# A change to a kernel

A Trainium2 kernel in Tile for eight cores. Each change is traced through the code before it is run; then its result is given, and at the end why.

## The inputs

From the reference program:

~~~python
D_MODEL = 1024
BATCH = 1
SEQ = 512
DEPTH = 1
GRID_W = 64
CTX_LEN = 256
N_ADA = 6
HG_HEADS = 8
HG_DK = 128
HG_DV = 128
HG_CHUNK = 64
CONV_CH = 1024
CONV_K = 31
ATT_HEADS = 8
ATT_KV_HEADS = 4
ATT_GROUP = ATT_HEADS // ATT_KV_HEADS
HEAD_DIM = 128
ROPE_THETA = 10000.0
Q_BLOCK = 128
PEER_HEADS = 8
PEER_NKEYS = 128
PEER_EXPERTS = PEER_NKEYS * PEER_NKEYS
PEER_DQ = 256
PEER_TOPK = 16
PEER_BLOCK = 128
N_BRANCH = 3
EPS = 1e-6
ALPHA = (2 * DEPTH) ** 0.25
BETA = (8 * DEPTH) ** -0.25
IN_SPLITS = (
    ('hg_q', HG_HEADS * HG_DK),
    ('hg_f_fwd', HG_HEADS * HG_DK),
    ('hg_f_bwd', HG_HEADS * HG_DK),
    ('hg_i', HG_HEADS * HG_DV),
    ('hg_g', HG_HEADS * HG_DV),
    ('conv_glu', 2 * CONV_CH),
    ('att_q', ATT_HEADS * HEAD_DIM),
    ('att_k', ATT_KV_HEADS * HEAD_DIM),
    ('att_v', ATT_KV_HEADS * HEAD_DIM),
    ('merge_gate', N_BRANCH * D_MODEL),
)
IN_WIDTH = sum(w for _, w in IN_SPLITS)
_first_inputs = setup_float32
~~~

The reference program's inputs, by name, type and shape, before any split over the cores:

~~~text
x: bfloat16 [1, 512, 1024]
c: bfloat16 [1, 1024]
ctx: bfloat16 [1, 256, 1024]
c_ctx: bfloat16 [1024]
w_ada: bfloat16 [1, 1024, 6144]
b_ada: bfloat16 [1, 6144]
w_in: bfloat16 [1, 1024, 12288]
hg_lb_logits: bfloat16 [1, 2, 1024]
hg_norm_g: bfloat16 [1, 128]
w_hg_o: bfloat16 [1, 1024, 1024]
conv_dw: bfloat16 [1, 31, 1024]
conv_b: bfloat16 [1, 1024]
conv_ln_g: bfloat16 [1, 1024]
conv_ln_b: bfloat16 [1, 1024]
w_conv_o: bfloat16 [1, 1024, 1024]
att_qn_g: bfloat16 [1, 128]
att_kn_g: bfloat16 [1, 128]
w_att_o: bfloat16 [1, 1024, 1024]
w_out: bfloat16 [1, 1024, 1024]
ln1_g: bfloat16 [1, 1024]
ln1_b: bfloat16 [1, 1024]
peer_wq: bfloat16 [1, 1024, 2048]
peer_k1: bfloat16 [1, 128, 128]
peer_k2: bfloat16 [1, 128, 128]
peer_u: bfloat16 [1, 16384, 1024]
peer_v: bfloat16 [1, 16384, 1024]
ln2_g: bfloat16 [1, 1024]
ln2_b: bfloat16 [1, 1024]
~~~

## The kernel

This version passes the check below. Parts that the changes do not touch are left out, as marked.

~~~python
import numpy as np
import ml_dtypes
from concourse import mybir
import concourse.bass as bass
from concourse.masks import make_identity
from concourse.kernels.custom_comms.mesh import tile_mesh_allgather_device, tile_mesh_alltoall_device
BF = mybir.dt.bfloat16
F32 = mybir.dt.float32
U32 = mybir.dt.uint32
A = mybir.AluOpType
AF = mybir.ActivationFunctionType
AX = mybir.AxisListType
EX = ("core_a", "core_b", "hbm")
GROUPS = [list(range(8))]
EPS = 1e-6
ALPHA = 2.0 ** 0.25
TINY = float(np.finfo(np.float32).tiny)
def input_shard_spec():
    return {"peer_u": (None, EX, None), "peer_v": (None, EX, None)}
def _bf(a):
    return np.ascontiguousarray(a).astype(ml_dtypes.bfloat16)
def _level_masks():
    s = np.arange(128)[:, None]
    t = np.arange(128)[None, :]
    out = [(s == t)]
    for lv in range(7):
        n = 1 << lv
        out.append((s // (2 * n) == t // (2 * n)) & (s // n != t // n))
    return _bf(np.stack(out, 1).astype(np.float32))
def _rope_tables():
    t = np.arange(512)
    inv = 10000.0 ** (-np.arange(32, dtype=np.float64) / 32)
    ang = np.concatenate([(t // 64)[:, None] * inv, (t % 64)[:, None] * inv], -1)
    cos = np.repeat(np.cos(ang), 2, axis=-1)
    sin = np.repeat(np.sin(ang), 2, axis=-1)
    sin[:, 0::2] *= -1
    f = lambda a: np.ascontiguousarray(a.reshape(4, 128, 128).transpose(1, 0, 2)).astype(np.float32)
    return f(cos), f(sin)
def _select_rows():
    p, c, m = np.ogrid[:128, :4, :64]
    return _bf(((p % 16 == m // 4) & (m % 4 == c)).astype(np.float32))
def _quarter_mean():
    p = np.arange(64)
    return ((p[:, None] // 4 == p[None, :] // 4) * 0.25).astype(np.float32)
def _iota_tokens():
    return _bf(np.broadcast_to(np.arange(128, dtype=np.float32)[None, :, None], (128, 128, 8)))
def kernel(tc, ins, outs):
    nc = tc.nc
    V, S, P, T, Q = nc.vector, nc.scalar, nc.gpsimd, nc.tensor, nc.sync
    from contextlib import ExitStack
    est = ExitStack()
    cp = est.enter_context(tc.sbuf_pool(name="consts", bufs=1))
    big = est.enter_context(tc.sbuf_pool(name="big", bufs=1))
    ps = est.enter_context(tc.psum_pool(name="ps", bufs=1))
    def bt(kb, shape, dt, name, bufs=1):
        return big.tile(shape, dt, name=name, tag=name, offset=int(kb * 1024), bufs=bufs)
    def pt(tag, shape, dt=F32, bufs=1):
        return ps.tile(shape, dt, name=tag, tag=tag, bufs=bufs)
    def ag(out, src, stream=None):
        tile_mesh_allgather_device(tc, out, src, "R p f -> S p R f", replica_groups=GROUPS, stream=stream)
    ring = [0]
    def mm_tile():
        ring[0] += 1
        return one_tile() if ring[0] % 3 else fill_tile()
    def one_tile():
        return pt("mm", [128, 512], F32, 2)
    def fill_tile(dt=F32):
        return ps.tile([128, 1024 if dt == BF else 512], dt, name="fill", tag="fill", bufs=1)
    def tr_tile(dt=BF):
        return ps.tile([128, 1024 if dt == BF else 512], dt, name="tr", tag="tr", bufs=2)
    def after(a, b):
        tc.add_manual_dep(a.ins, b.ins.name, mybir.DependencyInfo(mybir.DependencyClass.Sync, mybir.DependencyReason.DATA))
    def sc_tile():
        return pt("sc", [128, 512], F32, 2)
    pid = Q.partition_id()
    rr = Q.snap(pid)
    kv = Q.snap(pid // 2)
    r0 = Q.snap(pid * 128)
    t0 = Q.snap(pid * 64)
    c0 = Q.snap(pid // 2 * 256)
    k0 = Q.snap(pid % 2 * 4)
    idb = cp.tile([128, 128], BF, name="idb")
    idf = cp.tile([128, 128], F32, name="idf")
    make_identity(nc, idf[:])
    V.tensor_copy(idb[:], idf[:])
    mhalf = cp.tile([128, 64], F32, name="mhalf")
    V.memset(mhalf[:], -0.5)
    onesb = cp.tile([128, 128], BF, name="onesb")
    V.memset(onesb[:], 1.0)
    wj = [cp.tile([128, 8, 128], BF, name=f"wj{j}") for j in range(3)]
    adaB = cp.tile([128, 8, 4], F32, name="adaB")
    cols1 = cp.tile([128, 16], F32, name="cols1")
    cols2 = cp.tile([128, 35], F32, name="cols2")
    k1T = cp.tile([128, 128], BF, name="k1T")
    k2T = cp.tile([128, 128], BF, name="k2T")
    selr = cp.tile([128, 4, 64], BF, name="selr")
    qmean = cp.tile([64, 64], F32, name="qmean")
    epsc = cp.tile([128, 1], F32, name="epsc")
    V.memset(epsc[:], EPS)
    iot16 = cp.tile([128, 16], BF, name="iot16")
    xl = cp.tile([64, 1024], BF, name="xl")
    thg = [cp.tile([128, 512], BF, name=f"thg{j}") for j in range(3)]
    p1 = tc.sbuf_pool(name="p1", bufs=1)
    w1 = p1.__enter__()
    rowsc = w1.tile([16, 128], BF, name="rowsc")
    rows1 = w1.tile([16, 128], BF, name="rows1")
    rows2 = w1.tile([35, 128], BF, name="rows2")
    def rows_bcast(dst, cols, n, m=128):
        for j in range(n):
            T.transpose(dst[0:m, j * 128:(j + 1) * 128], cols[:, j:j + 1].to_broadcast([128, m]), idf[:])
    def rsqrt(dst, src, n, parts=128):
        P.tensor_tensor(dst, src, mhalf[0:parts, 0:n], A.pow)
    xn = bt(0, [128, 6, 1024], BF, "xn")
    dg = bt(32, [128, 31, 128], BF, "dg")
    xT = bt(44, [128, 8, 768], BF, "xT")
    wtok = bt(56, [128, 8, 4, 128], BF, "wtok")
    wsec = {n: bt(64 + 2 * i, [128, 8, 128], BF, "w_" + n) for i, n in enumerate(("ff", "fb", "q", "g", "ca", "cg"))}
    for n, kb in (("m0", 40), ("m1", 42)):
        wsec[n] = bt(kb, [128, 8, 128], BF, "w_" + n)
    wsec["m2"] = bt(24, [128, 8, 128], BF, "w_m2")
    wa = bt(82, [128, 6, 8, 128], BF, "wa")
    sl = lambda ap: ap.rearrange("(k p) -> k p", p=128)
    S.dma_start(out=rowsc[0:8, :], in_=sl(ins["c"][0]))
    S.dma_start(out=rowsc[8:16, :], in_=sl(ins["c_ctx"][:]))
    wada = ins["w_ada"][0].rearrange("(k p) (j n) -> p j k n", p=128, n=1024)
    def load_ada(j):
        return Q.dma_start(out=wa[:, j, :, :], in_=wada[:, j, :, bass.ds(r0, 128)])
    cr = ins["ctx"][0].rearrange("(a p) d -> p a d", p=128)
    xr = ins["x"][0].rearrange("(a p) d -> p a d", p=128)
    S.dma_start(out=xn[:, 0:2, 0:512], in_=cr[:, :, 0:512])
    adaR = bt(140, [128, 8, 16], F32, "adaR")
    ada1 = bt(140.5, [128, 16], F32, "ada1")
    abias = bt(140.75, [128, 2, 2, 2, 2], F32, "abias")
    rowsb = bt(141, [10, 128], BF, "rowsb")
    colsb = bt(141.5, [128, 10], F32, "colsb")
    wa01 = wa[:, 0:2].rearrange("p j k n -> p j (k n)").rearrange("p j (k n) -> p j k n", n=256)
    for j in range(2):
        Q.dma_start(out=wa01[:, j], in_=wada[:, j, bass.ds(k0, 4), bass.ds(c0, 256)])
    bada = ins["b_ada"][0].rearrange("(j n) -> j n", n=1024)
    for j in range(2):
        Q.dma_start(out=rowsb[6 + 2 * j:8 + 2 * j, :], in_=bada[j, bass.ds(c0, 256)].rearrange("(b n) -> b n", b=2))
    Q.dma_start(out=rowsb[0:6, :], in_=bada[:, bass.ds(r0, 128)])
    S.dma_start(out=rows1[0:8, :], in_=sl(ins["ln1_g"][0]))
    S.dma_start(out=rows1[8:16, :], in_=sl(ins["ln1_b"][0]))
    S.dma_start(out=xn[:, 2:6, 0:512], in_=xr[:, :, 0:512])
    Q.dma_start(out=rows2[0:31, :], in_=ins["conv_dw"][0][:, bass.ds(r0, 128)])
    Q.dma_start(out=rows2[31:32, :], in_=ins["conv_b"][:, bass.ds(r0, 128)])
    Q.dma_start(out=rows2[32:33, :], in_=ins["conv_ln_g"][:, bass.ds(r0, 128)])
    Q.dma_start(out=rows2[33:34, :], in_=ins["conv_ln_b"][:, bass.ds(r0, 128)])
    S.dma_start(out=rows2[34:35, :], in_=ins["hg_norm_g"][0:1, :])
    ET = mybir.EngineType
    man = tc.manual_schedule(engines={ET.PE, ET.DVE, ET.Activation})
    man.__enter__()
    tp = tr_tile()
    T.transpose(tp[:, 0:16], rowsc[:], idb[0:16, 0:16])
    colsc = w1.tile([128, 16], F32, name="colsc")
    V.tensor_copy(colsc[:], tp[:, 0:16])
    csig = w1.tile([128, 16], F32, name="csig")
    S.activation(csig[:], colsc[:], AF.Sigmoid)
    cT = w1.tile([128, 8, 2], BF, name="cT")
    for i in range(2):
        V.tensor_tensor(cT[:, :, i], csig[:, 8 * i:8 * i + 8], colsc[:, 8 * i:8 * i + 8], A.mult)
    tp = tr_tile()
    T.transpose(tp[:, 0:10], rowsb[:], idb[0:10, 0:10])
    V.tensor_copy(colsb[:], tp[:, 0:10])
    for b in range(2):
        for j in range(2):
            V.tensor_scalar(abias[:, b, :, j, :], colsb[:, 6 + 2 * j + b:7 + 2 * j + b].unsqueeze(2).to_broadcast([128, 2, 2]), float(j), 0.5, A.add, A.mult)
    bcol = w1.tile([128, 6], F32, name="bcol")
    V.tensor_copy(bcol[:, 2:6], colsb[:, 2:6])
    V.tensor_scalar(bcol[:, 4:5], bcol[:, 4:5], 1.0, None, A.add)
    pa = mm_tile()
    pav = pa[:, 0:16].rearrange("p (b h j c) -> p b h j c", b=2, h=2, j=2)
    cTh = cT[:].rearrange("p (h k) c -> p h k c", h=2)
    for j in range(2):
        for b in range(2):
            for k in range(4):
                T.matmul(pav[:, b, :, j, :], wa01[:, j, k, 128 * b:128 * b + 128], cTh[:, :, k, :], start=k == 0, stop=k == 3)
    ada1_done = V.tensor_tensor(ada1[:], pa[:, 0:16], abias[:].rearrange("p b h j c -> p (b h j c)"), A.add)
    tile_mesh_allgather_device(tc, adaR[:], ada1[:], "R p f -> S p R f", replica_groups=GROUPS)
    adaA = w1.tile([128, 8, 4], F32, name="adaA")
    adv = adaR[:].rearrange("p (s h) (b g f) -> p s h b g f", h=2, b=2, g=2)
    V.tensor_tensor(adaA[:].rearrange("p (s b) f -> p s b f", b=2), adv[:, :, 0, :, 0, :], adv[:, :, 1, :, 1, :], A.add)
    tp = tr_tile()
    T.transpose(tp[:, 0:16], rows1[:], idb[0:16, 0:16])
    V.tensor_copy(cols1[:], tp[:, 0:16])
    def hold(**kw):
        after(Q.dma_start(**kw), ada1_done)
    hold(out=xn[:, 0:2, 512:1024], in_=cr[:, :, 512:1024])
    hold(out=xn[:, 2:6, 512:1024], in_=xr[:, :, 512:1024])
    win = ins["w_in"][0].rearrange("(k p) (c n) -> p k c n", p=128, n=128)
    def load_in(dst, blk):
        after(Q.dma_start(out=dst, in_=win[:, :, bass.ds(blk, 1), :].rearrange("p k c n -> p k (c n)")), ada1_done)
    load_in(wsec["ff"][:], rr + 8)
    load_in(wsec["fb"][:], rr + 16)
    load_in(wsec["q"][:], rr)
    load_in(wtok[:, :, 0, :], rr + 24)
    load_in(wtok[:, :, 1, :], kv + 68)
    load_in(wtok[:, :, 2, :], kv + 64)
    load_in(wtok[:, :, 3, :], rr + 56)
    masks = bt(117, [128, 8, 128], BF, "masks")
    hold(out=masks[:], in_=nc.inline_tensor(_level_masks(), name="lvmask")[:])
    cosT = bt(128, [128, 4, 128], F32, "cosT")
    sinT = bt(130, [128, 4, 128], F32, "sinT")
    c_np, s_np = _rope_tables()
    gq = w1.tile([128, 128], BF, name="gq")
    gk = w1.tile([128, 128], BF, name="gk")
    hold(out=cosT[:], in_=nc.inline_tensor(c_np, name="ropec")[:])
    hold(out=sinT[:], in_=nc.inline_tensor(s_np, name="ropes")[:])
    hold(out=gq[:], in_=ins["att_qn_g"][0:1, :].to_broadcast([128, 128]))
    hold(out=gk[:], in_=ins["att_kn_g"][0:1, :].to_broadcast([128, 128]))
    load_in(wsec["cg"][:], rr + 48)
    load_in(wsec["ca"][:], rr + 40)
    for j in range(2, 6):
        after(load_ada(j), ada1_done)
    load_in(wsec["g"][:], rr + 32)
    kn = w1.tile([128, 2, 128], BF, name="kn")
    hold(out=kn[:, 0, :], in_=ins["peer_k1"][0])
    hold(out=kn[:, 1, :], in_=ins["peer_k2"][0])
    for j in range(3):
        load_in(wsec[f"m{j}"][:], rr + (72 + 8 * j))
    for j, n in enumerate(("w_hg_o", "w_conv_o", "w_att_o")):
        hold(out=wj[j][:], in_=ins[n][0].rearrange("(k p) n -> p k n", p=128)[:, :, bass.ds(r0, 128)])
    hold(out=xl[:], in_=ins["x"][0][bass.ds(t0, 64), :])
    hold(out=selr[:], in_=nc.inline_tensor(_select_rows(), name="selrows")[:])
    hold(out=qmean[:], in_=nc.inline_tensor(_quarter_mean(), name="qmeanm")[:])
    hold(out=iot16[:], in_=nc.inline_tensor(_bf(np.tile(np.arange(16, dtype=np.float32), (128, 1))), name="iota16")[:])
    wout = bt(96, [128, 8, 1024], BF, "wout")
    wor = ins["w_out"][0].rearrange("(k p) n -> p k n", p=128)
    def wout_load():
        for i in range(2):
            hold(out=wout[:, 4 * i:4 * i + 4, :], in_=wor[:, 4 * i:4 * i + 4, :])
    wqr = ins["peer_wq"][0].rearrange("(k p) n -> p k n", p=128)
    wqk = {}
    def wq_load(*ks, gate=None):
        for k in ks:
            wqk[k] = bt(64 + 4 * k, [128, 2048], BF, f"wqk{k}")
            after(Q.dma_start(out=wqk[k][:], in_=wqr[:, k, :]), gate or ada1_done)
    wq_load(3)
    xparts = ((1, slice(0, 256)), (0, slice(256, 768)))
    coef = lambda k, c: (adaA[:, k, 2 + c:3 + c], adaA[:, k, c:c + 1])
    def mod(eng, dst, src, k, c):
        sc_, sh_ = coef(k, c)
        if eng is S:
            S.activation(dst, src, AF.Identity, bias=sh_, scale=sc_)
        else:
            eng.tensor_scalar(dst, src, sc_, sh_, A.mult, A.add)
    xtp = {}
    def x_tr(k):
        xtp[k] = tr_tile() if k % 4 < 2 else ps.tile([128, 1024], BF, name="mm", tag="mm", bufs=2)
        for a in range(6):
            T.transpose(xtp[k][:, a * 128:(a + 1) * 128], xn[:, a, k * 128:(k + 1) * 128], idb[:])
    for k in range(8):
        x_tr(k)
        for c, sl_ in xparts[::-1]:
            mod(S if k % 2 else V, xT[:, k, sl_], xtp[k][:, sl_], k, c)
    tp = tr_tile()
    T.transpose(tp[:, 0:35], rows2[:], idb[0:35, 0:35])
    V.tensor_copy(cols2[:], tp[:, 0:35])
    V.tensor_scalar(cols2[:, 32:35], cols2[:, 32:35], 0.5, None, A.mult)
    cdw = w1.tile([128, 31], F32, name="cdw")
    V.tensor_scalar(cdw[:], cols2[:, 0:31], 0.5, None, A.mult)
    dgi = [0]
    def dgs(n):
        for i in range(dgi[0], min(31, dgi[0] + n)):
            V.tensor_scalar(dg[:, i, :], idb[:], cdw[:, i:i + 1], None, A.mult)
        dgi[0] = min(31, dgi[0] + n)
    def dgs_act(n):
        for i in range(dgi[0], min(31, dgi[0] + n)):
            S.activation(dg[:, i, :], idb[:], AF.Copy, scale=cdw[:, i:i + 1])
        dgi[0] = min(31, dgi[0] + n)
    def feat(w, o, ks, ctx=False):
        lo, n = (0, 256) if ctx else (256, 512)
        for k in ks:
            T.matmul(o[:, 0:n], w[:, k, :], xT[:, k, lo:lo + n], start=k == 0, stop=k == 7)
    FF = [bt(120 + 3 * i, [128, 768], F32, n) for i, n in enumerate(("Ff", "Fb"))]
    KK = [w1.tile([128, 768], BF, name=n) for n in ("Kf", "Kb")]
    TT = {}
    def tprod(lv, d):
        src = TT[lv - 1, d] if lv else FF[d][:, 256:768]
        if lv >= 8:
            return
        v2 = src.rearrange("p (n two) -> p n two", two=2)
        t2 = w1.tile([128, 512 >> (lv + 1)], F32, name=f"T{d}_{lv}")
        V.tensor_tensor(t2[:], v2[:, :, 0], v2[:, :, 1], A.mult)
        TT[lv, d] = t2[:]
    def forget_post(d, o, ctx):
        lo, m = (0, 256) if ctx else (256, 512)
        S.activation(KK[d][:, lo:lo + m], o[:, 0:m], AF.Sigmoid, scale=-1.0)
        S.activation(FF[d][:, lo:lo + m], o[:, 0:m], AF.Sigmoid)
        V.tensor_scalar(FF[d][:, lo:lo + m], FF[d][:, lo:lo + m], TINY, None, A.max)
    all8 = range(8)
    o1 = mm_tile()
    feat(wsec["ff"], o1, all8)
    dgs(12)
    forget_post(0, o1, False)
    o2 = mm_tile()
    feat(wsec["fb"], o2, all8)
    tprod(0, 0)
    dgs(6)
    forget_post(1, o2, False)
    o3 = mm_tile()
    feat(wsec["q"], o3, all8)
    kd = w1.tile([128, 512], BF, name="kd", tag="b512", bufs=3)
    V.tensor_tensor(kd[:], KK[0][:, 256:768], KK[1][:, 256:768], A.add)
    tprod(0, 1)
    qsg = w1.tile([128, 512], F32, name="qsg", tag="f512", bufs=3)
    qs = w1.tile([128, 512], BF, name="qs")
    S.activation(qsg[:], o3[:], AF.Sigmoid)
    o4 = mm_tile()
    feat(wsec["ff"], o4, all8, True)
    V.tensor_tensor(qs[:], qsg[:], o3[:], A.mult)
    Qd = [bt(126 + i, [128, 512], BF, n) for i, n in enumerate(("Qf", "Qb"))]
    for d in range(2):
        V.tensor_tensor(Qd[d][:], qs[:], FF[d][:, 256:768], A.mult)
    forget_post(0, o4, True)
    o5 = mm_tile()
    feat(wsec["fb"], o5, all8, True)
    forget_post(1, o5, True)
    wq_load(0)
    vv = w1.tile([128, 6, 256], BF, name="vv")
    vi, va = vv[:, :, 0:128], vv[:, :, 128:256]
    QK = bt(0, [128, 10, 128], F32, "QK")
    r1 = bt(5, [128, 8, 128], F32, "r1")
    r2 = bt(9, [128, 8, 128], F32, "r2")
    QR = bt(13, [128, 10, 128], BF, "QR")
    CG = bt(16, [128, 8, 128], F32, "CG")
    SG = bt(20, [128, 8, 128], F32, "SG")
    ss = w1.tile([128, 20], F32, name="ss")
    junk = w1.tile([128, 128], BF, name="junk")
    fills, posts = [], []
    def add_fill(pe, post=None):
        fills.append((pe, post))
    def run_fill(n):
        for _ in range(n):
            if fills:
                pe, post = fills.pop(0)
                pe()
                if post:
                    posts.append(post)
    def run_posts():
        todo = posts[:]
        posts.clear()
        for p_ in todo:
            p_()
    def tok_item(a):
        box = {}
        n = 384 if a < 2 else 512
        def half(ks):
            if 0 in ks:
                box["o"] = mm_tile()
            for k in ks:
                T.matmul(box["o"][:, 0:n], xT[:, k, a * 128:(a + 1) * 128], wtok[:, k, 0:n // 128, :].rearrange("p c n -> p (c n)"), start=k == 0, stop=k == 7)
        def post():
            o = box["o"]
            if a < 2:
                V.tensor_copy(QK[:, 8 + a, :], o[:, 256:384])
            else:
                V.tensor_copy(QK[:, 0:8, :].rearrange("p (c a) n -> p c a n", c=2)[:, ::-1, a - 2, :], o[:, 256:512].rearrange("p (c n) -> p c n", c=2))
            S.copy(vv[:, a, :], o[:, 0:256])
            for i in (8 + a,) if a < 2 else (a + 2, a - 2):
                S.activation(junk[:], QK[:, i, :], AF.Square, accum_out=ss[:, i:i + 1])
        add_fill(lambda: half(range(4)))
        add_fill(lambda: half(range(4, 8)), post)
    def feat_item(name, post):
        box = {}
        def half(ks):
            if 0 in ks:
                box["o"] = one_tile() if name == "g" else mm_tile()
            feat(wsec[name], box["o"], ks)
        add_fill(lambda: half(range(4)))
        add_fill(lambda: half(range(4, 8)), lambda: post(box["o"]))
    ch = lambda t, c: t[:, c * 128:(c + 1) * 128]
    cth = w1.tile([128, 512], F32, name="cth", tag="f512", bufs=3)
    ub = w1.tile([128, 542], BF, name="ub")
    V.memset(ub[:], 0.0)
    gth = w1.tile([128, 512], BF, name="gth", tag="b512", bufs=3)
    sg = w1.tile([128, 512], F32, name="sg", tag="f512", bufs=3)
    uc = w1.tile([128, 512], BF, name="uc")
    ucs = w1.tile([128, 512], BF, name="ucs", tag="b512", bufs=3)
    gk2 = w1.tile([128, 128], F32, name="gk2")
    ada2 = w1.tile([128, 4], F32, name="ada2")
    def g_post(o):
        S.activation(gth[:], o[:], AF.Tanh, scale=0.5)
        V.scalar_tensor_tensor(sg[:], gth[:], 1.0, o[:], A.add, A.mult)
    def cg_post(o):
        S.activation(cth[:], o[:], AF.Tanh, scale=0.5)
    def ca_post(o):
        V.scalar_tensor_tensor(ub[:, 15:527], cth[:], 1.0, o[:], A.add, A.mult)
    cbox = {}
    def taps(i0, i1):
        if i0 == 0:
            cbox["o"] = fill_tile()
        for i in range(i0, i1):
            T.matmul(cbox["o"][:], dg[:, i, :], ub[:, i:i + 512], start=i == 0, stop=i == 30)
    def taps_post():
        S.activation(uc[:], cbox["o"][:], AF.Identity, bias=cols2[:, 31:32])
        S.activation(ucs[:], cbox["o"][:], AF.Square, bias=cols2[:, 31:32])
    abox = {}
    def ada_pe():
        pb = tr_tile(F32)
        abox["o"] = pb
        for j in range(2, 6):
            for k in range(8):
                T.matmul(pb[:, 2 * j:2 * j + 2], wa[:, j, k, :], cT[:, k, :], start=k == 0, stop=k == 7)
    def ada_post():
        V.tensor_tensor(ada2[:], abox["o"][:, 4:12].rearrange("p (j s) -> p j s", s=2)[:, :, 0], bcol[:, 2:6], A.add)
        tile_mesh_allgather_device(tc, adaB[:], ada2[:], "R p f -> S p R f", replica_groups=GROUPS)
    kbox = {}
    def kn_pe():
        kbox["o"] = tr_tile()
        for i in range(2):
            T.transpose(kbox["o"][:, i * 128:(i + 1) * 128], kn[:, i, :], idb[:])
    def kn_post():
        V.tensor_copy(k1T[:], kbox["o"][:, 0:128])
        V.tensor_copy(k2T[:], kbox["o"][:, 128:256])
# ... lines 417 to 425 left out
    one1 = w1.tile([128, 256], F32, name="one1")
    V.memset(one1[:], 1.0)
    EE = [w1.tile([128, 256], F32, name=n) for n in ("Ef", "Eb")]
# ... lines 429 to 432 left out
    def ctx_scan(d):
        if d == 0:
            V.tensor_tensor_scan(rv(EE[0][:, 0:255]), rv(FF[0][:, 1:256]), one1[:, 0:255], 1.0, A.mult, A.mult)
        else:
            V.tensor_tensor_scan(EE[1][:, 1:256], FF[1][:, 0:255], one1[:, 0:255], 1.0, A.mult, A.mult)
        V.tensor_tensor(KK[d][:, 0:256], KK[d][:, 0:256], EE[d][:], A.mult)
    kts = []
    def ctx_tr():
        for d in range(2):
            tp = tr_tile()
            for a in range(2):
                T.transpose(tp[:, a * 128:(a + 1) * 128], KK[d][:, a * 128:(a + 1) * 128], idb[:])
            kt = w1.tile([128, 2, 128], BF, name=f"kt{d}")
            S.copy(kt[:], tp[:, 0:256].rearrange("p (a n) -> p a n", a=2))
            kts.append(kt)
    def ctx_state(ds):
        for d in ds:
            o = tr_tile(F32)
            for a in range(2):
                T.matmul(o[:, 0:128], kts[d][:, a, :], vi[:, a, :], start=a == 0, stop=a == 1)
            st = w1.tile([128, 128], BF, name=f"st{d}")
            S.copy(st[:], o[:, 0:128])
            S0.append(st)
    def rope_tables_g(a):
        if a == 0:
            P.tensor_scalar(gk2[:], gk[:], float(np.sqrt(128.0)), None, A.mult)
        for i, g in enumerate((gq, gk2)):
            op = P.tensor_tensor(CG[:, 4 * i + a, :], cosT[:, a, :], g[:], A.mult)
            if i == 0 and marks:
                after(op, marks[-1])
            P.tensor_tensor(SG[:, 4 * i + a, :].rearrange("p (n two) -> p n two", two=2), sinT[:, a, :].rearrange("p (n two) -> p n two", two=2), sw(g[:]), A.mult)
    def rope_a(i):
        if i == 0:
            V.tensor_scalar(ss[:, 0:10], ss[:, 0:10], 128 * EPS, None, A.add)
            rsqrt(ss[:, 10:20], ss[:, 0:10], 10)
        V.tensor_tensor(r1[:, 4 * i:4 * i + 4, :], QK[:, 4 * i:4 * i + 4, :], CG[:, 4 * i:4 * i + 4, :], A.mult)
    def rope_b(i):
        hs = slice(4 * i, 4 * i + 4)
        V.tensor_tensor(prt(r2[:, hs, :]), prt(QK[:, hs, :])[:, :, ::-1], prt(SG[:, hs, :]), A.mult)
    def rope_c():
        V.tensor_tensor(QR[:, 0:4, :], r1[:, 0:4, :], r2[:, 0:4, :], A.add)
        V.tensor_tensor(r1[:, 4:8, :], r1[:, 4:8, :], r2[:, 4:8, :], A.add)
        for a in range(2):
            V.scalar_tensor_tensor(QR[:, 8 + a, :], QK[:, 8 + a, :], ss[:, 18 + a:19 + a], gk2[:], A.mult, A.mult)
        for a in range(4, 8):
            S.activation(QR[:, a, :], r1[:, a, :], AF.Copy, scale=ss[:, 10 + a:11 + a])
    def many(*fs):
        for f in fs:
            f()
    nm = w1.tile([128, 4, 8], F32, name="nm")
    pT = w1.tile([128, 6, 512], BF, name="pT")
    at_box = {}
    def att_scores(a):
        oa, ob = (sc_tile(), sc_tile()) if a == 2 else (one_tile(), one_tile())
        T.matmul(oa[:, 0:512], qkT[:, a, :], qkT[:, 4:8, :].rearrange("p a n -> p (a n)"), start=True, stop=True)
        T.matmul(ob[:, 0:256], qkT[:, a, :], qkT[:, 8:10, :].rearrange("p a n -> p (a n)"), start=True, stop=True)
        at_box[a] = (oa, ob)
    def att_max(a):
        oa, ob = at_box[a]
        V.tensor_reduce(nm[:, a, 0:1], oa[:, 0:512], axis=AX.X, op=A.max)
        V.tensor_reduce(nm[:, a, 1:2], ob[:, 0:256], axis=AX.X, op=A.max)
        V.tensor_scalar(nm[:, a, 2:3], nm[:, a, 0:1], nm[:, a, 1:2], -1.0, A.max, A.mult)
        V.tensor_scalar(nm[:, a, 2:3], nm[:, a, 2:3], ss[:, 10 + a:11 + a], None, A.mult)
    def att_exp(a):
        oa, ob = at_box[a]
        pe = w1.tile([128, 768], BF, name="pe", tag="pe", bufs=2)
        sc_ = ss[:, 10 + a:11 + a]
        S.activation(pe[:, 0:512], oa[:, 0:512], AF.Exp, bias=nm[:, a, 2:3], scale=sc_, accum_out=nm[:, a, 3:4])
        S.activation(pe[:, 512:768], ob[:, 0:256], AF.Exp, bias=nm[:, a, 2:3], scale=sc_, accum_out=nm[:, a, 4:5])
        at_box[a] = pe
    def att_norm(a):
        pe = at_box[a]
        V.tensor_tensor(nm[:, a, 5:6], nm[:, a, 3:4], nm[:, a, 4:5], A.add)
        V.reciprocal(nm[:, a, 6:7], nm[:, a, 5:6])
        V.tensor_scalar(pe[:], pe[:], nm[:, a, 6:7], None, A.mult)
    def att_tr(a):
        tp = tr_tile()
        for b in range(6):
            T.transpose(tp[:, b * 128:(b + 1) * 128], at_box[a][:, b * 128:(b + 1) * 128], idb[:])
        S.copy(pT[:, :, a * 128:(a + 1) * 128], tp[:, 0:768].rearrange("p (b n) -> p b n", b=6))
    mbox = {}
    def m_pe(j):
        mbox[j] = sc_tile() if j == 2 else pt("acc", [128, 512])
        feat(wsec[f"m{j}"], mbox[j], all8)
    def m_post(j):
        S.activation(thg[j][:], mbox[j][:], AF.Tanh, scale=0.5)
    qkT = w1.tile([128, 10, 128], BF, name="qkT")
    def qk_tr():
        for i in range(2):
            tp = tr_tile()
            for a in range(5):
                T.transpose(tp[:, a * 128:(a + 1) * 128], QR[:, 5 * i + a, :], idb[:])
            S.copy(qkT[:, 5 * i:5 * i + 5, :], tp[:, 0:640].rearrange("p (a n) -> p a n", a=5))
    un = {}
    ur = ins["peer_u"][0].rearrange("(a p) d -> p a d", p=128)
    def u_load(i, gate=None):
        un[i] = bt((136, 140, 56, 60, 32, 36, 48, 52)[i], [128, 2, 1024], BF, f"un{i}")
        after(Q.dma_start(out=un[i][:], in_=ur[:, 2 * i:2 * i + 2, :]), gate or ada1_done)
    warm = w1.tile([128, 1], F32, name="warm")
# ... lines 532 to 539 left out
    middle = {4: lambda: ctx_state([1]), 5: lambda: kn_pe(), 7: lambda: att_scores(0)}
    S.activation(warm[:], epsc[:], AF.Exp)
    nfill = {-1: 2, 0: 2, 1: 2, 2: 4, 3: 4, 4: 2, 5: 2, 6: 2, 7: 2, 8: 2}
    run_fill(2)
# ... lines 544 to 546 left out
    first = [True]
    def pv(dst, v, p_):
        T.matmul(dst, v, p_, start=first[0], stop=False, skip_group_check=True)
        first[0] = False
    def pm_tile():
        return w1.tile([128, 4, 128], BF, name="pm", tag="pm", bufs=5)
# ... lines 553 to 634 left out
    sq = w1.tile([128, 512], BF, name="sq", tag="b512", bufs=3)
    hg1 = w1.tile([128, 512], F32, name="hg1", tag="f512", bufs=3)
    rs = w1.tile([128, 8], F32, name="rs")
    st1 = w1.tile([128, 8], F32, name="st1")
    stA = w1.tile([128, 8, 8], F32, name="stA")
    hg2 = w1.tile([128, 512], BF, name="hg2")
    mv = w1.tile([128, 24], F32, name="mv")
    cn = w1.tile([128, 512], F32, name="cn", tag="f512", bufs=3)
    cnt = w1.tile([128, 512], F32, name="cnt", tag="f512", bufs=3)
    cv2 = w1.tile([128, 512], BF, name="cv2")
    at2 = w1.tile([128, 512], BF, name="at2")
# ... lines 646 to 716 left out
    def u_tr(n, act=False, late=None):
        for i in range(uidx[0], uidx[0] + n):
            if late is not None:
                tp = ps.tile([128, 1024], BF, name="sc", tag="sc", bufs=2)
            else:
                ring[0] += 1
                tp = fill_tile(BF) if ring[0] % 3 == 0 else ps.tile([128, 1024], BF, name="mm", tag="mm", bufs=2)
# ... lines 724 to 736 left out
    vsb = bt(32, [128, 16, 1024], BF, "vsb")
    vr = ins["peer_v"][0].rearrange("(a p) d -> p a d", p=128)
    g1row = w2.tile([64, 1024], F32, name="g1row")
    g2b = w2.tile([128, 1024], F32, name="g2b")
    Gp = w2.tile([128, 8], F32, name="Gp")
    Bp = w2.tile([128, 8], F32, name="Bp")
# ... lines 743 to 747 left out
    mixb = w2.tile([128, 512], BF, name="mixb")
    def proj(n, j, act):
        o = mm_tile()
        for k in range(8):
            T.matmul(o[:], wj[j][:, k, :], act[:, k, :], start=k == 0, stop=k == 7)
        if n == 0:
            V.scalar_tensor_tensor(mix[:], thg[j][:], 1.0, o[:], A.add, A.mult)
        else:
            V.scalar_tensor_tensor(mt[:], thg[j][:], 1.0, o[:], A.add, A.mult)
            V.tensor_tensor(mixb[:] if n == 2 else mix[:], mix[:], mt[:], A.add)
    def grow(g, c, m, scale):
        for i in range(2):
            o = sc_tile()
            rows_bcast(o, adaB[:, 4 * i:4 * i + 4, c], 4, m)
            S.activation(g[:, 512 * i:512 * i + 512], o[0:m, :], AF.Copy, scale=scale)
    g2c = w2.tile([128, 8], BF, name="g2c")
# ... lines 764 to 770 left out
    mixA = w2.tile([128, 8, 64], BF, name="mixA")
# ... lines 772 to 775 left out
    bst = w2.tile([64, 2, 6], F32, name="bst")
# ... lines 777 to 790 left out
    def gated(**kw):
        after(Q.dma_start(**kw), z0)
    lnr = {}
    for n in ("ln1_g", "ln1_b"):
        lnr[n] = w2.tile([64, 1024], BF, name=n + "r")
        gated(out=lnr[n][:], in_=ins[n][0:1, :].to_broadcast([64, 1024]))
    for n in ("ln2_g", "ln2_b"):
        lnr[n] = w2.tile([64, 256], BF, name=n + "r")
        gated(out=lnr[n][:], in_=ins[n][0].rearrange("(c n) -> c n", c=4).unsqueeze(0).to_broadcast([16, 4, 256]))
    iod = w2.tile([128, 128, 8], BF, name="iod")
    gated(out=iod[:], in_=nc.inline_tensor(_iota_tokens(), name="iotatok")[:])
    bag = w2.tile([64, 4], F32, name="bag")
# ... lines 803 to 814 left out
    nb = w2.tile([64, 1024], BF, name="nb")
    hl = w2.tile([128, 8, 64], BF, name="hl")
    ht = w2.tile([128, 4, 64], F32, name="ht")
# ... lines 818 to 834 left out
    qT = w2.tile([128, 16, 64], BF, name="qT")
# ... lines 836 to 844 left out
        after(Q.dma_start(out=vsb[:, 2 * i:2 * i + 2, :], in_=vr[:, 2 * i:2 * i + 2, :]), first_q)
    x1 = bt(124, [64, 1024], F32, "x1")
    res = bt(136, [64, 4, 256], F32, "res")
    rh = bt(140, [64, 2, 4, 256], BF, "rh")
    after(P.tensor_tensor(x1[:], nb[:], lnr["ln1_g"][:], A.mult), cpq)
    P.tensor_tensor(x1[:], x1[:], lnr["ln1_b"][:], A.add)
    P.tensor_scalar(x1[:], x1[:], ALPHA, None, A.mult)
    for j in range(4):
        Q.dma_start(out=res[:, j, :], in_=x1[16 * j:16 * j + 16, :].rearrange("q (c n) -> q c n", c=4))
    nqmean = w2.tile([64, 64], F32, name="nqmean")
# ... lines 855 to 857 left out
    SS = []
# ... lines 859 to 866 left out
    W = bt(96, [128, 16, 512], BF, "W")
    wperm = lambda ap: ap.rearrange("p (j s q) -> p s j q", j=4, s=8)
    def u_step(e):
        o = mm_tile()
        for k in range(8):
            T.matmul(o[:], uT[:, e, k, :], hA[:, :, k, :], start=k == 0, stop=k == 7)
        return S.activation(wperm(W[:, e, :]), o[:].rearrange("p (s j q) -> p s j q", s=8, j=4), AF.Gelu_apprx_tanh)
    v8 = [w2.tile([128, 4, 16], F32, name=f"v8_{i}") for i in range(2)]
    ix = [w2.tile([128, 4, 16], U32, name=f"ix{i}") for i in range(2)]
    for i in range(2):
        for h in range(4):
            tm = w2.tile([128, 128], F32, name="tm", tag="tm", bufs=2)
# ... lines 879 to 883 left out
    ixb = w2.tile([128, 2, 4, 16], BF, name="ixb")
    for i in range(2):
        P.tensor_copy(ixb[:, i], ix[i][:])
    cand = w2.tile([128, 4, 112], F32, name="cand")
    V.tensor_tensor(cand[:, :, 0:64].rearrange("p h (a b) -> p h a b", b=16), v8[0][:, :, 0:4].unsqueeze(3).to_broadcast([128, 4, 4, 16]), v8[1][:].unsqueeze(2).to_broadcast([128, 4, 4, 16]), A.add)
    V.tensor_tensor(cand[:, :, 64:112].rearrange("p h (a b) -> p h a b", b=4), v8[0][:, :, 4:16].unsqueeze(3).to_broadcast([128, 4, 12, 4]), v8[1][:, :, 0:4].unsqueeze(2).to_broadcast([128, 4, 12, 4]), A.add)
    c16 = w2.tile([128, 4, 16], F32, name="c16")
    pos = w2.tile([128, 4, 16], U32, name="pos")
    for h in range(4):
        tm = w2.tile([128, 112], F32, name="tm", tag="tm", bufs=2)
# ... lines 894 to 898 left out
    d16 = w2.tile([128, 4, 16], F32, name="d16")
    V.tensor_tensor(d16[:], c16[:], c16[:, :, 0:1].to_broadcast([128, 4, 16]), A.subtract)
    pk = w2.tile([128, 3, 64], BF, name="pk")
    pkv = lambda i: pk[:, i, :].rearrange("p (h j) -> p h j", h=4)
    tq = w2.tile([128, 4, 64], U32, name="tq")
# ... lines 904 to 908 left out
    ab = w2.tile([128, 2, 64], BF, name="ab")
# ... lines 910 to 912 left out
    for i in range(2):
        eq = w2.tile([128, 4, 16, 16], BF, name="eq", tag="eq", bufs=2)
# ... lines 915 to 918 left out
    for e in range(10):
        u_step(e)
        if e == 5:
            S.activation(d16[:], d16[:], AF.Exp)
            Z = w2.tile([128, 8], F32, name="Z")
# ... lines 924 to 926 left out
    pkT = w2.tile([128, 3, 64], BF, name="pkT")
# ... lines 928 to 935 left out
    def g_step(g):
        j = g // 2
        bcp = lambda i: pkT[:, i, 8 * g:8 * g + 8].unsqueeze(1).to_broadcast([128, 128, 8])
        oh1 = w2.tile([128, 128, 8], BF, name="oh1", tag="oh1", bufs=2)
        oh2 = w2.tile([128, 128, 8], BF, name="oh2", tag="oh2", bufs=2)
# ... lines 941 to 956 left out
    def wmul(j, hs=(0, 1)):
        for h in hs:
            es = slice(8 * h, 8 * h + 8)
            wv = W[:, es, 128 * j:128 * j + 128].rearrange("p e (s q) -> p e s q", s=8)
            r = V.tensor_tensor(wv, wv, Gr[j][:, :, es, :].rearrange("p s e q -> p e s q"), A.mult)
        return r
    def v_half(j, i, mid=None):
        hs = slice(512 * i, 512 * i + 512)
        o = mm_tile()
        for e in range(16):
            T.matmul(o[:], W[:, e, 128 * j:128 * j + 128], vsb[:, e, hs], start=e == 0, stop=e == 15)
            if e == 7 and mid:
                mid()
        V.tensor_tensor(part[j][:, hs], o[:], g2b[:, hs], A.mult)
    fo = {}
    def f_pre(j):
        fo[j] = sc_tile()
        for i in range(2):
            T.matmul(fo[j][0:64, 0:256], idb[0:64, 0:64], rh[:, i, j, :], start=i == 0, stop=False)
    bgs = {}
    def f_stats(j, src):
        bs = w2.tile([64, 6], F32, name=f"bs{j}")
        bg = w2.tile([64, 8], F32, name=f"bg{j}")
        bgs[j] = bg
        V.bn_stats(bs[:], src)
        V.bn_aggr(bg[:, 0:2], bs[:])
        V.scalar_tensor_tensor(bg[:, 1:2], bg[:, 0:1], bg[:, 0:1], bg[:, 1:2], A.mult, A.add)
    def f_sel(j):
        o = fo[j]
        for c in range(4):
            T.matmul(o[0:64, 0:256], selr[:, c, :], parA[j][:, 256 * c:256 * c + 256], start=False, stop=c == 3)
        f_stats(j, o[0:64, 0:256])
    sr = [bt(64 + 4 * j, [64, 8, 256], BF, f"sr{j}") for j in range(2)]
    def f_gather(j):
        for r in range(8):
            Q.dma_start(out=sr[j][:, r, :], in_=parA[j][16 * r:16 * r + 16, :].rearrange("q (c n) -> q c n", c=4))
    def f_reduce(j):
        o = w2.tile([64, 256], F32, name="frd", tag="frd", bufs=2)
        fo[j] = o
        V.tensor_reduce(o[:], sr[j][:].rearrange("p r n -> p n r"), axis=AX.X, op=A.add)
        V.tensor_tensor(o[:], o[:], res[:, j, :], A.add)
        f_stats(j, o[:])
    def f_norm(j):
# ... lines 1000 to 1003 left out
        fn = w2.tile([64, 256], F32, name="fn", tag="fn", bufs=2)
        fin = w2.tile([64, 256], BF, name="fin", tag="fin", bufs=2)
# ... lines 1006 to 1017 left out
    def f_out(j):
        tile_mesh_allgather_device(tc, fA[j][:], bgs[j][:], "R p f -> S p R f", replica_groups=GROUPS)
        Q.dma_start(out=outv[:, j, :, :], in_=fA[j][:])
# ... lines 1021 to 1067 left out
~~~

## The check

Each version is built for the chip and then run in the instruction-level simulator with its race detector on. The run must end, and the outputs must be finite and agree with the reference within bounds. A version can fail by a data race, a semaphore race, a deadlock, NaN or inf, wrong values, a read of memory that it has not written, or a refusal by the build. The simulator fills memory that was never written with NaN and refuses most reads of bytes that still belong to an earlier tile. Tile gives a tile its slot at its first write; tiles of one tag take their slots in the order in which the code first writes them, while other ready work may be reordered; a deadlock over slots is found when the kernel is built. The race detector takes semaphore waits and drains, with what follows from them, as order. Queue order serves between TensorE's matmuls and transposes, except in the row-tile case below; on another engine it does not order a compute instruction's write after an earlier compute instruction's read, whatever the distance. It also counts as data races, when nothing orders them, two engines on one PSUM bank and 32-partition quadrant, reads included; two matmuls from different row tiles of one tiling mode into one bank and quadrant; and two Pool instructions in which different Q7 cores both read or both write the same 16 partitions, the cores being counted from each operand's start partition. A wait on an engine's compute instruction covers its earlier compute instructions. Most reads of SBUF or PSUM bytes last written under another tensor's name are refused, padding included.

## Change 1, to the kernel above

~~~diff
--- before.py
+++ after.py
@@ -134,29 +134,30 @@
     rowsb = bt(141, [10, 128], BF, "rowsb")
     colsb = bt(141.5, [128, 10], F32, "colsb")
     wa01 = wa[:, 0:2].rearrange("p j k n -> p j (k n)").rearrange("p j (k n) -> p j k n", n=256)
+    bada = ins["b_ada"][0].rearrange("(j n) -> j n", n=1024)
     for j in range(2):
         Q.dma_start(out=wa01[:, j], in_=wada[:, j, bass.ds(k0, 4), bass.ds(c0, 256)])
-    bada = ins["b_ada"][0].rearrange("(j n) -> j n", n=1024)
-    for j in range(2):
-        Q.dma_start(out=rowsb[6 + 2 * j:8 + 2 * j, :], in_=bada[j, bass.ds(c0, 256)].rearrange("(b n) -> b n", b=2))
+        if j == 0:
+            Q.dma_start(out=rowsb[6:10, :].rearrange("(j b) n -> j b n", b=2), in_=bada[0:2, bass.ds(c0, 256)].rearrange("j (b n) -> j b n", b=2))
     Q.dma_start(out=rowsb[0:6, :], in_=bada[:, bass.ds(r0, 128)])
-    S.dma_start(out=rows1[0:8, :], in_=sl(ins["ln1_g"][0]))
-    S.dma_start(out=rows1[8:16, :], in_=sl(ins["ln1_b"][0]))
-    S.dma_start(out=xn[:, 2:6, 0:512], in_=xr[:, :, 0:512])
     Q.dma_start(out=rows2[0:31, :], in_=ins["conv_dw"][0][:, bass.ds(r0, 128)])
     Q.dma_start(out=rows2[31:32, :], in_=ins["conv_b"][:, bass.ds(r0, 128)])
     Q.dma_start(out=rows2[32:33, :], in_=ins["conv_ln_g"][:, bass.ds(r0, 128)])
     Q.dma_start(out=rows2[33:34, :], in_=ins["conv_ln_b"][:, bass.ds(r0, 128)])
-    S.dma_start(out=rows2[34:35, :], in_=ins["hg_norm_g"][0:1, :])
     ET = mybir.EngineType
     man = tc.manual_schedule(engines={ET.PE, ET.DVE, ET.Activation})
     man.__enter__()
+    csig = w1.tile([128, 16], F32, name="csig")
+    S.activation(csig[:, 0:1], epsc[:], AF.Sigmoid)
     tp = tr_tile()
     T.transpose(tp[:, 0:16], rowsc[:], idb[0:16, 0:16])
     colsc = w1.tile([128, 16], F32, name="colsc")
     V.tensor_copy(colsc[:], tp[:, 0:16])
-    csig = w1.tile([128, 16], F32, name="csig")
     S.activation(csig[:], colsc[:], AF.Sigmoid)
+    S.dma_start(out=rows1[0:8, :], in_=sl(ins["ln1_g"][0]))
+    S.dma_start(out=rows1[8:16, :], in_=sl(ins["ln1_b"][0]))
+    S.dma_start(out=xn[:, 2:6, 0:512], in_=xr[:, :, 0:512])
+    S.dma_start(out=rows2[34:35, :], in_=ins["hg_norm_g"][0:1, :])
     cT = w1.tile([128, 8, 2], BF, name="cT")
     for i in range(2):
         V.tensor_tensor(cT[:, :, i], csig[:, 8 * i:8 * i + 8], colsc[:, 8 * i:8 * i + 8], A.mult)
~~~

### Trace

1. The hunk, in order:
   - `bada` moves above the `wa01` loop.
   - Two DMAs into `rowsb[6 + 2 * j:8 + 2 * j, :]` become one, issued at `j == 0`, with destination `rowsb[6:10, :].rearrange("(j b) n -> j b n", b=2)`.
   - Four `S.dma_start` calls (`rows1` twice, `xn[:, 2:6, 0:512]`, `rows2[34:35]`) move below the second sigmoid, inside the manual schedule.
   - `csig` is allocated earlier, and `S.activation(csig[:, 0:1], epsc[:], AF.Sigmoid)` is added.
   - No semaphore, PSUM tag or bank is changed by hand.

2. `bada` is only a view of `ins["b_ada"][0]` as `(j n) -> j n`, [6, 1024]. Its first use now follows its definition inside the loop. The move moves no bytes.

3. Does the DRAM side pick the right values? `bada[0:2, bass.ds(c0, 256)]` is [2, 256], and `"j (b n) -> j b n"` with b=2 gives [2, 2, 128]. `c0` is `pid // 2 * 256`: 0 for core 0, 256 for core 3, 768 for core 7, so the last column is 1023, in bounds. Element (j, b, n) should land in row 6 + 2j + b. The old loop gave rows 6, 7 at j=0 and 8, 9 at j=1. Logically the two agree.

4. Does the SBUF side reach those rows? `rowsb` is [10, 128] BF, 256 bytes per partition, at 141 KiB. The slice has one partition dim of 4. After the rearrange, dim 0 is j, 2 partitions apart, count 2; dim 1 is b, one partition apart, count 2; dim 2 is n, 128 elements. Dim 1 is thus a non-leading dim that steps a whole partition. The Trainium skill's page "DMA: Bandwidth & Descriptors" says that such an SBUF-side pattern builds and runs but mis-addresses: the partition comes from dim 0 only, and later steps run inside that partition's row. Its exemption is a destination walked through a DGE shape register, and no printed line sets one up.

5. By that rule the addresses are:
   - j=0, b=0: partition 6, bytes 0 to 255 of the row. Correct.
   - j=0, b=1: partition 6, 128 elements further, bytes 256 to 511, which is 141.25 to 141.5 KiB, past the end of `rowsb`.
   - j=1, b=0: partition 8, correct.
   - j=1, b=1: partition 8, again 141.25 to 141.5 KiB.

   `colsb` starts at 141.5 KiB, so it is untouched. Rows 7 and 9 get nothing.

6. Does anything else write rows 7 and 9? `Q.dma_start(out=rowsb[0:6, :], ...)` covers rows 0 to 5. The removed loop was the other writer. Could the two outer dims fold back into one partition dim of 4? Their steps, 2 rows and 1 row, would allow it, but no printed line performs that fold; this stays the main uncertainty.

7. The reader is `T.transpose(tp[:, 0:10], rowsb[:], idb[0:10, 0:10])`, over all ten partitions. Rows 7 and 9 are then never-written bytes. Past that read, what rows 7 and 9 hold feeds `colsb`, then `abias`, `ada1` and the gather. The fault is met at the out-of-row write, or past the transpose.

8. Added sigmoid: `epsc` is written by `V.memset(epsc[:], EPS)` before it. `csig` is [128, 16] F32, and column 0 is overwritten by the full sigmoid after `colsc`. Both writes are on ScalarE, and Tile tracks the write-after-write on the tile. Input and output are SBUF fp32, legal for ScalarE. The early value is never read. The allocation moves without changing size.

9. Can the moved S DMAs starve a wait? They now sit behind the sigmoid, which waits on `colsc`, which waits on the `rowsc` transpose. The `rowsc` loads remain earlier on S, so there is no cycle. Readers come later in program order: `rows1` at the transpose into `cols1`, `xn` in `x_tr`, `rows2` before `cols2`. Each read has its DMA traced before it, so Tile places a completion wait.

10. Do the moved loads collide with others? `hold(out=xn[:, 2:6, 512:1024])` writes the other columns; `rows2[34:35]` is disjoint from rows 0 to 33; `rows1` halves are rows 0 to 7 and 8 to 15. All writes are disjoint. These moves close.

11. Weighing: the reordering and the early sigmoid hold. The merged DMA leaves rows 7 and 9 of `rowsb` unwritten on every schedule if the pattern is taken as the skill states it. The forecast is a read of never-written memory, with its out-of-row write in the same class. NaN downstream, or a build refusal of the partition split, is the nearest alternative; a fold of the two dims would let it pass.

Verdict before the run: it reads memory that it has not written, or goes out of bounds (chance of passing: 36 in 100).

### Result

The version read memory that it had not written, or went out of bounds.

~~~text
concourse.bass_interp.WorkerFailure: Worker process crashed during simulation: 1 (exit code 1), 2 (exit code 1), 3 (exit code 1), 4 (exit code 1), 5 (exit code 1), 6 (exit code 1), 7 (exit code 1), 8 (exit code 1)
Worker 1 raised ValueError: rowsb_159: access pattern [[256, 2], [1, 256]] at element offset 768, with 2-byte elements, spans bytes [0, 512) of each partition, counted from the tensor's first byte there, but the tensor's bytes there are [0, 256). On trn2 a run past the end does not wrap into the next partition: it lands on whatever is allocated after the tensor in the same one. Keep the access inside the tensor, or allocate one tensor that covers the whole range
(The other workers' errors are in this exception's `raised`, and on stderr.)
~~~

## Trying a fix

Steps 4 and 5 found this fault. The message's element offset 768 is row 6 of 128; [256, 2] is j stepping two rows, and [1, 256] is b folded with n. Its 512 bytes overrun the 256 of `rowsb`. Each j can have its own DMA with partitions in dim 0.

~~~diff
--- before.py
+++ after.py
@@ -139,5 +139,6 @@
         Q.dma_start(out=wa01[:, j], in_=wada[:, j, bass.ds(k0, 4), bass.ds(c0, 256)])
         if j == 0:
-            Q.dma_start(out=rowsb[6:10, :].rearrange("(j b) n -> j b n", b=2), in_=bada[0:2, bass.ds(c0, 256)].rearrange("j (b n) -> j b n", b=2))
+            for i in range(2):
+                Q.dma_start(out=rowsb[6 + 2 * i:8 + 2 * i, :], in_=bada[i, bass.ds(c0, 256)].rearrange("(b n) -> b n", b=2))
     Q.dma_start(out=rowsb[0:6, :], in_=bada[:, bass.ds(r0, 128)])
     Q.dma_start(out=rows2[0:31, :], in_=ins["conv_dw"][0][:, bass.ds(r0, 128)])
~~~

Each destination is now two whole rows with the partition as dim 0, so rows 6 to 9 are all written and nothing passes byte 256. Both loads stay ahead of the second `wa01` load, as the change intended. What remains is a second fault behind the first: the ScalarE DMAs now issued inside the manual schedule, and the early sigmoid into `csig`. Their writes are disjoint or tracked, so this risk is small. Chance of passing: 88 in 100.

The patched version passed the check.

The run confirms that the patched version builds and passes, with rows 6 to 9 written by two DMAs whose dim 0 is the partition; it was not run on a chip. The patch cures the fault and adds no order. It gives up the single merged DMA but keeps both bias loads ahead of the second `wa01` load. The early sigmoid and the moved DMAs passed with it, though no run tested them alone.

## Why change 1 failed

The deciding rule is in the Trainium skill (DMA: Bandwidth & Descriptors): a non-leading SBUF dim that steps whole partitions continues along the same partition. Before the change, each DMA filled two adjacent rows for one `j`, so dim 0 alone walked the partitions.

A chip would be harmed: by that rule rows 7 and 9 get no data from the merged DMA, and the transpose feeds whatever they held into `colsb` and `abias` (not run).

The trace in hindsight. Steps 4 and 5 decided it, and both hold. The doubt in step 6, whether `j` and `b` might fold into one partition dim of 4, is settled: `b` folded with `n` instead. Step 7 left two places open; the message puts the stop at the DMA's own access pattern, before the transpose, so the NaN path was not run. The patched version leaves the early sigmoid and the moved `S.dma_start` lines in place, and it passed the check, which supports steps 8 to 10 in the simulator.

To carry over. When DMAs into adjacent SBUF rows are merged through a `rearrange` that splits the partition dim, write out the [step, count] pairs and check that only dim 0 steps partitions and that the later dims stay within one row's bytes.
